# A change to a kernel

A Trainium2 kernel in raw Bass. Each change is traced through the code before it is run; then its result is given, and at the end why.

## The inputs

From the reference program:

~~~python
D_MODEL = 1024
BATCH = 1
SEQ = 256
DEPTH = 1
CHUNK = 64
N_META = 16
BLOCK = math.gcd(N_META, CHUNK)
N_MIXERS = 2
N_LAYERS_A = (DEPTH + N_MIXERS - 1) // N_MIXERS
N_LAYERS_B = DEPTH // N_MIXERS
EPS = 1e-6
D_FF = 2816
A_HEADS = 8
A_DK = D_MODEL // 2 // A_HEADS
A_DV = D_MODEL // A_HEADS
A_CONV = 4
A_QK = A_HEADS * A_DK
A_V = A_HEADS * A_DV
A_COLS = 2 * A_QK + 2 * A_V + 2 * A_HEADS
B_HEADS = 8
B_DK = 128
B_DV = D_MODEL // B_HEADS
B_F = B_HEADS * B_DK
B_I = B_HEADS * B_DV
B_COLS = 2 * B_F + 2 * B_I
DEPTH_2 = 2
HEAD_DIM = 64
N_ATT_HEADS = 8
ATT_WIDTH = N_ATT_HEADS * HEAD_DIM
N_CONV_GROUPS = 8
CONV_WIDTH = 512
MIX_WIDTH = ATT_WIDTH + CONV_WIDTH
IN_COLS = 4 * ATT_WIDTH + 4 * CONV_WIDTH
CONV_K = 3
DILATED_CONFIGS = ((128, 1), (512, 4), (2048, 16))
NUM_BUCKETS = 32
MAX_DISTANCE = 1024
Q_BLOCK = 128
_drawn_inputs = setup_inputs
def setup_inputs(seed=0):
    out = dict(first_inputs(seed))
    for name, value in second_inputs(seed + 1).items():
        if name != "x":
            out[name + "_2"] = value
    return out
def setup_inputs(seed=0):
    import zlib
    import numpy as np
    out = dict(_drawn_inputs(seed))
    spreads = {}
    factors = {'a_conv_b': 3.932, 'rel_bias_2': 3.425, 'post_norm_g_2': 4.11}
    for name, (base, spread) in spreads.items():
        noise = np.random.default_rng([zlib.crc32(name.encode()), seed]).standard_normal(out[name].shape)
        drawn = base * np.exp(spread * noise) if base else spread * noise
        out[name] = __import__('jax').numpy.asarray(drawn.astype(out[name].dtype))
    for name, factor in factors.items():
        out[name] = (out[name] * factor).astype(out[name].dtype)
    return out
~~~

## The kernel

This version passes the check below. Parts that the changes do not touch are left out, as marked.

~~~python
from contextlib import ExitStack
import numpy as np
import concourse.bass as bass
from concourse import mybir
F32 = mybir.dt.float32
F32R = mybir.dt.float32r
ALU = mybir.AluOpType
ACT = mybir.ActivationFunctionType
AX_X = mybir.AxisListType.X
P = 128
D = 1024
KT = D // P
S = 256
NMETA = 16
T = S + NMETA
DFF = 2816
NF = DFF // P
NH = 8
EPS = 1e-6
# ... lines 20 to 33 left out
V_C = V_CW2 + 24
V_GB = V_C + 8
NVEC = V_GB + 2
C_ID = 0
# ... lines 38 to 58 left out
    mult = (np.abs(rel) <= 64).astype(np.float64) + (rel % 4 == 0) + (rel % 16 == 0)
# ... lines 60 to 65 left out
        self.handle, self.count, self.at = handle, 0, {}
def tick(signal, event):
    signal.count += 1
    signal.at[event] = signal.count
    return signal.handle, 1
# ... lines 71 to 76 left out
def build(nc, xT, wst, wada, vec, cst, tab, rb, outT):
    ctx = ExitStack()
    with ctx:
        def sb(name, shape, dt=F32, c=ctx):
            return c.enter_context(nc.sbuf_tensor(name, shape, dt))
        NRAW, NW, NADR = 5, 5, 3
# ... lines 83 to 85 left out
        hT = sb("hT", [P, KT, T])
        u1 = sb("u1", [P, KT, T], F32R)
        u2 = sb("u2", [P, KT, T], F32R)
# ... lines 89 to 92 left out
        hyg = sb("hyg", [P, 2, T])
        wts = sb("wts", [P, 24])
        dz = sb("dz", [P, 256], F32R)
        sums = sb("sums", [P, 12])
# ... lines 97 to 102 stand in the diff
        gh = sb("gh", [P, 24])
        cact = sb("cact", [P, KT])
        mod = sb("mod", [P, 48])
# ... lines 106 to 110 left out
        rst = sb("rst", [P, 4])
        eps3 = sb("eps3", [P, 4])
        eps0 = sb("eps0", [P, 4])
        Bt = sb("Bt", [P, NH, 384])
        rbs = sb("rbs", [NH, 32])
        ps = ctx.enter_context(nc.psum_tensor("ps", [P, 8, 512], F32))
# ... lines 117 to 119 left out
        for n in (T, S):
# ... lines 121 to 128 left out
            if ax is None:
                ax = ExitStack()
                zp = sb("zp", [P, 2, T + 3], F32, ax)
                cv = sb("cv", [P, 2, T], F32, ax)
                qkA = sb("qk", [P, 8, T], F32, ax)
                vT = sb("vT", [P, 2, T], F32, ax)
                Vs = sb("Vs", [P, 3, NH, 130], F32, ax)
                SW = sb("SW", [P, 4, 640], F32, ax)
                ytm = sb("ytm", [P, 3, 2, P], F32, ax)
                og = sb("og", [P, NH, S], F32, ax)
# ... lines 139 to 149 left out
        qk, Vt, sg, Sb, PT, st_, at_, cu, cw_, m1, m2 = ([] for _ in range(11))
# ... lines 151 to 164 left out
        ident = cs[:, C_ID:C_ID + 128]
        ones = cs[:, C_ONE:C_ONE + 128]
        mk = cs[:, C_MASK:C_MASK + 272]
        r0 = tmp[:, 2, :]
# ... lines 169 to 173 left out
        gi, fx_, t1, t2, Fc, on = (g8[:, i, :] for i in range(6))
# ... lines 175 to 177 left out
        C_F, C_A, C_L = (0, 99), 66, (165, 205)
        NTOK, OFF = {"f0": T, "a": S, "f1": S, "l0": S}, {"f0": 0, "a": 16, "f1": 16, "l0": 16}
# ... lines 180 to 184 left out
        def tok_tiles(n):
            return [(0, 128), (128, 256)] + ([(256, 272)] if n == T else [])
# ... lines 187 to 196 left out
        def norm_gain(i, k):
            return vc[:, V_NG + 8 * i + k:V_NG + 8 * i + k + 1]
        def tap_of(l, tap, j):
            return vc[:, V_CW2 + 12 * l + 4 * tap + j:V_CW2 + 12 * l + 4 * tap + j + 1]
        def a_tap(tap, j):
            return vc[:, V_CW + 8 * tap + j:V_CW + 8 * tap + j + 1]
        signals = []
        def signal(name):
            signals.append(Signal(ctx.enter_context(nc.semaphore(name))))
            return signals[-1]
        s_raw = [signal(f"raw_landed{i}") for i in range(NRAW)]
        s_adr = [signal(f"adr_landed{i}") for i in range(NADR)]
        s_x = [signal(f"x_landed{i}") for i in range(4)]
        s_vec, s_cst, s_msk, s_fold = signal("vec_landed"), signal("cst_landed"), signal("msk_landed"), signal("fold_landed")
# ... lines 211 to 223 stand in the diff
        s_zero, s_cv, s_gate, s_acol, s_swm, s_swd, s_den, s_og = signal("zp_zeroed"), signal("conv_tap"), signal("gate_step"), signal("acol_made"), signal("sw_masked"), signal("sw_weighted"), signal("den_step"), signal("og_times_y")
        s_sb, s_max, s_rec, s_cu, s_tap, s_fin = signal("sb_made"), signal("max_made"), signal("rec_made"), signal("cu_zeroed"), signal("tap_made"), signal("out_made")
        s_eps, s_one, s_xacc, s_pow, s_bias, s_accy, s_accg = signal("eps_set"), signal("ones_set"), signal("x_sq_added"), signal("pow_made"), signal("bias_row"), signal("sq_added"), signal("sqg_added")
        s_hp, s_pad, s_nrm, s_m2, s_cp = signal("h_added_pool"), signal("pads_set"), signal("p_normalised"), signal("m2_made"), signal("conv_gated")
# ... lines 228 to 230 left out
        def at(s, event):
            return s.at.get(event, 1) if counting[0] else s.at[event]
        def read(key):
            b, k = bank[key]
            return s_bank[b].handle, k
        def reading(key):
            return s_bank[bank[key][0]].handle, 1
        def bank_of(key):
            return bank[key][0]
        def tensor(e):
            rot, spare, uses = [0], [], [0] * 8
            def place(key, b=None):
                if b is None:
                    b = spare.pop() if spare else rot[0] % 4
                    rot[0] += b < 4
                if uses[b]:
                    e.wait_ge(s_bank[b].handle, uses[b])
                uses[b] += 1
                bank[key] = (b, uses[b])
                return b
# ... lines 251 to 265 left out
            def dense(count):
                for _ in range(count):
                    e.matmul(ps[:, 4, 0:256], dz[:, 0:128], dz[:, :], start=True, stop=True)
# ... lines 269 to 271 left out
            def head(keys, c, x1, x2, n, high, low, order=range(KT), fill=6, hook=None):
                e.wait_ge(s_split.handle, c + len(keys))
                b_ = [place(key) for key in keys]
                dense(fill)
                for i, kt in enumerate(order):
                    if hook:
                        hook(i)
                    o = kt * P
                    last = i == KT - 1
                    e.wait_ge(*high(kt))
                    if last:
                        e.wait_ge(*low(kt))
                        for j, b in enumerate(b_):
                            m = products(ps[:, b, 0:n], c + j, kt, x1[:, kt, :], x2[:, kt, :], False, True)
                            m.then_inc(*tick(s_proj, keys[j]))
                            last_of[c + j] = keys[j]
                        break
                    for j, b in enumerate(b_):
                        e.matmul(ps[:, b, 0:n], w1[:, (c + j) % NW, o:o + P], x1[:, kt, :], start=i == 0, stop=False)
                        e.matmul(ps[:, b, 0:n], w2[:, (c + j) % NW, o:o + P], x1[:, kt, :], start=False, stop=False)
                    e.wait_ge(*low(kt))
                    for j, b in enumerate(b_):
                        e.matmul(ps[:, b, 0:n], w1[:, (c + j) % NW, o:o + P], x2[:, kt, :], start=False, stop=False)
                if len(keys) == 4:
                    spare.append(7)
# ... lines 297 to 302 left out
            def spread(key, b, n, col):
                b = place(key, b)
                for j, (a, z) in enumerate(sum_tiles(n)):
                    m = e.transpose(ps[:, b, a:z], col[0:z - a, j:j + 1].broadcast_to([z - a, P]),
                                    cs[0:z - a, C_ID:C_ID + z - a])
                m.then_inc(*tick(s_spread, key))
            def u_of(s):
                return (lambda k: (s_u1.handle, at(s_u1, (s, k)))), (lambda k: (s_u2.handle, at(s_u2, (s, k))))
# ... lines 311 to 316 left out
            def first_stage():
                x1, x2 = u1[:, :, :], u2[:, :, :]
# ... lines 319 to 392 left out
            def mixer_out(s, c, x1, x2, high, low, order, hook=None):
                keys = [("out", s, j) for j in range(KT)]
# ... lines 395 to 413 left out
            def both_scales(s, n, rows_of_gains=False):
                if rows_of_gains:
                    gain_rows(0)
                    dense(1)
                e.wait_ge(s_pow.handle, at(s_pow, ("r1", s)))
                spread(("r1", s), 6, n, rst)
                if rows_of_gains:
                    gain_rows(1)
                    dense(3)
                else:
                    dense(6)
                e.wait_ge(s_pow.handle, at(s_pow, ("r2", s)))
                spread(("r2", s), 5, n, rst2)
            def gain_rows(half):
                b = place(("grow", half))
                e.wait_ge(s_G.handle, at(s_G, ("GP", 1)))
                for j in range(4):
                    k = 4 * half + j
                    m = e.transpose(ps[:, b, 128 * j:128 * j + 128], GP2[:, 1, k:k + 1].broadcast_to([P, P]), ident)
                m.then_inc(*tick(s_grow, half))
# ... lines 434 to 439 stand in the diff
                    for j, (a, z) in enumerate(tok_tiles(T)):
                        m = e.transpose(ps[0:z - a, b, 128 * j:128 * j + 128], vT[:, h % 2, a:z], ident)
                    m.then_inc(*tick(s_vtr, h))
                def gate_block(h):
                    block(("og", h), c + 17 + h, x1[:, :, 16:T], x2[:, :, 16:T], S)
                def weights(k):
                    e.wait_ge(s_gate.handle, at(s_gate, "nM"))
                    b = place(("mask", k), 4)
# ... lines 448 to 451 left out
                    m.then_inc(*tick(s_mask, k))
                    e.wait_ge(s_qkA.handle, at(s_qkA, 4 + k))
# ... lines 454 to 460 left out
                    m.then_inc(*tick(s_score, ("a", k)))
                def sums_over_keys(h):
                    e.wait_ge(*read(("score", h)))
                    if h == NH - 1:
                        e.wait_ge(*read(("vt", h)))
                    b = place(("num", h), None if h < NH - 2 else 5 + 2 * (h % 2))
                    for t, parts in enumerate(((0, 256), (128, 384, 512))):
                        for j, o in enumerate(parts):
                            m = e.matmul(ps[:, b, 130 * t:130 * t + 129], SW[:, h % 4, o:o + 128], Vs[:, j, h, 0:129],
                                         start=j == 0, stop=j == len(parts) - 1, skip_group_check=True)
                    m.then_inc(*tick(s_num, h))
                def output(h):
                    e.wait_ge(*read(("num", h)))
                    b = place(("y", h), 6)
                    for t in range(2):
# ... lines 476 to 485 stand in the diff
                b = place(("gt",), 6)
                for j, (a, z) in enumerate(tok_tiles(T)):
                    e.transpose(ps[0:z - a, b, 8 * j:8 * j + 8], t1[:, a:z], cs[0:8, C_ID:C_ID + 8])
# ... lines 489 to 491 left out
                m.then_inc(*tick(s_gtr, 0))
# ... lines 493 to 509 left out
            def second_stage():
                x1, x2 = u1[:, :, 0:S], u2[:, :, 0:S]
# ... lines 512 to 514 left out
                def spread_scale(i):
                    if i == KT // 2:
                        e.wait_ge(s_pow.handle, at(s_pow, ("r2", "a")))
                        spread(("r2", "a"), 5, S, rst2)
                keys = [("in", 1, i) for i in range(2 * NF)]
# ... lines 520 to 522 left out
            def attention(l):
                x1, x2 = u1[:, :, 0:S], u2[:, :, 0:S]
# ... lines 525 to 551 left out
                keys = [("qk", l, j) for j in range(8)]
# ... lines 553 to 578 left out
            def token_outputs():
# ... lines 580 to 597 left out
                early = KT - NW
# ... lines 599 to 603 left out
                        last_of[c + i] = ("tok", i, 1, 1)
                rows_of_h(0)
                for i in range(early, KT):
                    products_of(i, 1)
# ... lines 608 to 614 stand in the diff
            both_scales("f1", S)
            attention(0)
            mixer_out("l0", C_L[0] + 32, m1[0], m2[0], lambda k: (s_m1.handle, at(s_m1, (0, k))),
                      lambda k: (s_m2.handle, at(s_m2, (0, k))), ORDER)
            both_scales("l0", S, True)
            attention(1)
            token_outputs()
        def scalar(e):
            made = [0]
            def split_to(c):
                while made[0] <= min(c, NCHUNK - 1):
                    k = made[0]
                    made[0] += 1
                    e.wait_ge(s_raw[k % NRAW].handle, 16 * (k // NRAW + 1))
                    if k >= NW:
                        e.wait_ge(s_proj.handle, at(s_proj, last_of[k - NW]))
                    e.copy(w1[:, k % NW, :], raw[:, k % NRAW, :]).then_inc(*tick(s_upper, k))
            def proj(key):
                e.wait_ge(s_proj.handle, at(s_proj, key))
            def out_of(key, n=S):
                return ps[:, bank_of(key), 0:n]
# ... lines 636 to 698 left out
            def mixer_out(s, c):
                for j in range(KT):
# ... lines 701 to 710 left out
                    e.mul(y, src, gain).then_inc(*reading(key))
            def gain_rows():
                for half in range(2):
                    e.wait_ge(s_grow.handle, at(s_grow, half))
                    e.copy(grow[:, 512 * half:512 * half + 512], ps[:, bank_of(("grow", half)), :]).then_inc(
                        *reading(("grow", half)))
            def normalised(s, n, shift):
                for k in range(KT):
                    e.wait_ge(*(read(("r2", s)) if k == KT - 1 else (s_tmp.handle, at(s_tmp, (s, k)))))
                    nxt = {"f0": "a", "f1": "l0", "l0": "l1"}[s]
                    if shift is None:
                        e.copy(u1[:, k, 0:n], tmp[:, k % 4, 0:n]).then_inc(*tick(s_u1, (nxt, k)))
                    else:
                        e.activation(u1[:, k, 0:n], tmp[:, k % 4, 0:n], ACT.Identity, bias=shift(k)).then_inc(
# ... lines 725 to 747 stand in the diff
                    if j == 3:
                        e.wait_ge(s_gact.handle, at(s_gact, "abs"))
                        e.activation(t2, t1, ACT.Exp, scale=-1.0).then_inc(*tick(s_gact, "exp"))
                        e.wait_ge(s_gact.handle, at(s_gact, "exp"))
                        e.activation(t1, t2, ACT.Ln, bias=cs[0:8, C_ONE:C_ONE + 1]).then_inc(*tick(s_gact, "ln"))
                    e.wait_ge(s_cv.handle, at(s_cv, (j, 2)))
                    e.activation(qkA[:, j, :], cv[:, i, :], ACT.Silu, bias=vc[:, V_CB + j:V_CB + j + 1]).then_inc(
                        *tick(s_qkA, j))
                e.wait_ge(s_acol.handle, at(s_acol, "acol"))
                e.activation(emc[:, :, :], ps[:, 6, 32:48].rearrange("p (t h) -> p t h", h=8), ACT.Exp,
# ... lines 758 to 765 stand in the diff
                        e.wait_ge(*(read(("mask", k)) if i else (s_swm.handle, at(s_swm, h))))
                        for j, (_, o, ta, te, np_) in enumerate(COL):
                            w = SW[0:np_, h % 4, o:o + te - ta]
                            m = e.activation(w, w, ACT.Exp, bias=acol[0:np_, j, h:h + 1])
                        m.then_inc(*tick(s_sw, h))
                def sums_over_keys(h):
# ... lines 772 to 774 left out
                    b = bank_of(("num", h))
                    e.mul(ytm[:, h % 3, 0, :], ps[:, b, 0:128], den[:, h % 3, 2:3])
                    m = e.mul(ytm[:, h % 3, 1, :], ps[:, b, 130:258], den[:, h % 3, 3:4])
                    m.then_inc(*reading(("num", h)))
                def output(h):
                    e.wait_ge(*read(("y", h)))
                    e.copy(y1[:, h, :], og[:, h, :]).then_inc(*tick(s_y1, h))
# ... lines 782 to 787 stand in the diff
                    if 0 < h < NH - 2:
                        output(h - 1)
                    sums_over_keys(h)
                    if h % 2 == 0 and h < NH - 2:
                        weights(h // 2 + 1)
                for h in (5, 6, 7):
# ... lines 794 to 803 stand in the diff
                    proj(key)
                    if before:
                        e.wait_ge(*read(before))
                    e.activation(cw_[l][:, 4, :], out_of(key), ACT.Tanh, scale=0.5).then_inc(*tick(s_tanh, key))
                def split_mix(k, src):
                    e.copy(m1[l][:, k, :], src).then_inc(*tick(s_m1, (l, k)))
                split_to(c + NW - 1)
                for j in range(8):
                    if j > 3:
                        split_to(c + j + NW - 1)
                    proj(("qk", l, j))
                    b = bank_of(("qk", l, j))
                    e.copy(qk[l][:, j, :], ps[:, b, S - 1::-1] if j < 4 else ps[:, b, 0:S]).then_inc(*reading(("qk", l, j)))
# ... lines 817 to 834 left out
                for i in range(21):
# ... lines 836 to 853 left out
                    elif p_ == 0:
                        proj(key)
                        if k > 1:
                            e.wait_ge(*read(("g", l, i - 3)))
                        e.copy(cw_[l][:, 0, :], out_of(key)).then_inc(*reading(key))
            def token_outputs():
                split_to(NCHUNK - 1)
                for t in range(2):
                    for hf in range(2):
                        proj(("tok", KT - 1, t, hf))
                        e.activation(ygf[:, 1024 * t + 512 * hf:1024 * t + 512 * hf + 512], ps[:, bank_of(("tok", t, hf)), :],
                                     ACT.Square, scale=1.0 / 32,
                                     accum_out=st4[:, 2 * t + hf:2 * t + hf + 1]).then_inc(*tick(s_osq, (t, hf)))
            def shift_of(l):
                return lambda k: mod[:, 24 * l + k:24 * l + k + 1]
# ... lines 869 to 877 stand in the diff
            ffn_out(1, "f1", S)
            normalised("f1", S, shift_of(0))
            attention(0)
# ... lines 881 to 883 left out
            normalised("l0", S, shift_of(1))
            attention(1)
            token_outputs()
        def vector(e):
            made, added = [0], [0]
            def split_to(c):
                while made[0] <= min(c, NCHUNK - 1):
                    k = made[0]
                    made[0] += 1
                    e.wait_ge(s_upper.handle, k + 1)
                    e.tensor_tensor(w2[:, k % NW, :], raw[:, k % NRAW, :], w1[:, k % NW, :].bitcast(F32),
                                    ALU.subtract).then_inc(*tick(s_split, k))
            def proj(key):
                e.wait_ge(s_proj.handle, at(s_proj, key))
            def out_of(key, n=S):
                return ps[:, bank_of(key), 0:n]
# ... lines 900 to 973 left out
                e.tensor_copy(msh[:, 0:3], sst[:, 0:3]).then_inc(*tick(s_stat, ("msh", "x")))
                e.tensor_scalar(eps0[:, 0:3], sst[:, 0:3], EPS, None, ALU.mult).then_inc(*tick(s_stat, ("eps", "x")))
                split_to(6)
                e.wait_ge(s_spread.handle, at(s_spread, ("r1", "x")))
                e.tensor_copy(r0, ps[:, 6, 0:T]).then_inc(*reading(("r1", "x")))
# ... lines 979 to 1035 left out
            def first_scale(s, n, eps_of):
                tt = sum_tiles(n)
                e.wait_ge(s_colsum.handle, at(s_colsum, ("sum", s) if s[0] == "f" else ("sq", s, 7)))
                if eps_of is None:
                    m = e.tensor_scalar(sst[:, 0:2], ps[:, 7, 0:4:2], EPS, None, ALU.add)
                else:
                    m = e.tensor_tensor(sst[:, 0:2], ps[:, 7, 0:4:2], eps_of[:, 0:2], ALU.add)
                    if n == T:
                        m = e.tensor_tensor(sst[0:16, 2:3], ps[0:16, 7, 4:5], eps_of[0:16, 2:3], ALU.add)
                m.then_inc(*tick(s_stat, ("sst", s)))
                e.wait_ge(s_stat.handle, at(s_stat, ("sst", s)))
                e.reciprocal(inv[:, 0:len(tt)], sst[:, 0:len(tt)]).then_inc(*tick(s_stat, ("inv", s)))
                e.wait_ge(s_stat.handle, at(s_stat, ("inv", s)))
                for j, (a, z) in enumerate(tt):
                    m = e.tensor_scalar(msq[0:z - a, j:j + 1], ps[0:z - a, 7, 2 * j + 1:2 * j + 2], inv[0:z - a, j:j + 1],
                                        msh[0:z - a, j:j + 1], ALU.mult, ALU.add)
                m.then_inc(*reading(("sum", s)))
            def second_scale(s, n):
                tt = sum_tiles(n)
                e.wait_ge(s_pow.handle, at(s_pow, ("r1", s)))
                e.wait_ge(s_colsum.handle, at(s_colsum, ("sumc", s)))
                e.wait_ge(*read(("sum", s)))
                for j, (a, z) in enumerate(tt):
                    m = e.tensor_scalar(msq[0:z - a, j:j + 1], ps[0:z - a, 5, j:j + 1], rst[0:z - a, j:j + 1],
                                        msq[0:z - a, j:j + 1], ALU.mult, ALU.add)
                m.then_inc(*reading(("sumc", s)))
                e.wait_ge(*read(("sumc", s)))
                e.tensor_scalar(msh[:, 0:len(tt)], msq[:, 0:len(tt)], EPS, None, ALU.max).then_inc(*tick(s_stat, ("max", s)))
            def scaled(s, k, n):
                m = e.tensor_tensor(yg[:, k, 0:n], yg[:, k, 0:n], ps[:, 6, 0:n], ALU.mult)
                if k == KT - 1:
                    m.then_inc(*reading(("r1", s)))
                else:
                    m.then_inc(*tick(s_scaled, (s, k)))
            def h_added(s, k, n):
                h = hT[:, k, OFF[s]:OFF[s] + n]
                e.wait_ge(s_scaled.handle, at(s_scaled, (s, k)))
                e.tensor_tensor(h, h, yg[:, k, 0:n], ALU.add).then_inc(*tick(s_hd, (s, k)))
            def normalised(s, nxt, n, gain, shift, eps_of):
# ... lines 1075 to 1086 left out
                for k in range(KT):
# ... lines 1088 to 1094 left out
                    if k == 0:
                        e.wait_ge(s_spread.handle, at(s_spread, ("r2", s)))
                    if k in (0, 4):
                        e.wait_ge(s_hd.handle, at(s_hd, (s, k)))
                    else:
                        e.wait_ge(s_hp.handle, at(s_hp, (s, k)))
                    m = e.scalar_tensor_tensor(tmp[:, k % 4, 0:n], hT[:, k, OFF[s]:OFF[s] + n], gain(k), ps[:, 5, 0:n],
                                               ALU.mult, ALU.mult)
                    if k == KT - 1:
                        m.then_inc(*reading(("r2", s)))
                    else:
                        m.then_inc(*tick(s_tmp, (s, k)))
                    if k:
                        lower(k - 1)
# ... lines 1109 to 1121 stand in the diff
                        e.tensor_scalar(fx_, fx_, vc[0:8, V_GB + 1:V_GB + 2], None, ALU.add).then_inc(*tick(s_gate, "f"))
                    elif stage == 2:
                        e.wait_ge(s_gact.handle, at(s_gact, "ln"))
                        e.scalar_tensor_tensor(t2, fx_, 0.0, t1, ALU.min, ALU.subtract).then_inc(*tick(s_gate, "lf"))
                        e.memset(on, 1.0).then_inc(*tick(s_gate, "on"))
                        e.wait_ge(s_gate.handle, at(s_gate, "on"))
                        e.tensor_tensor_scan(Fc, on, t2, 0.0, ALU.mult, ALU.add).then_inc(*tick(s_gate, "F"))
                        e.wait_ge(s_gate.handle, at(s_gate, "F"))
                        e.tensor_tensor(t1, gi, Fc, ALU.subtract).then_inc(*tick(s_gate, "a"))
                        e.wait_ge(s_gate.handle, at(s_gate, "a"))
                        e.tensor_tensor_scan(t2, on, t1, 0.0, ALU.mult, ALU.max).then_inc(*tick(s_gate, "M"))
                    elif stage == 3:
                        e.wait_ge(s_gate.handle, at(s_gate, "M"))
                        e.tensor_scalar(rows[:, 0, :], t2[:, 16:T], -1.0, None, ALU.mult).then_inc(*tick(s_gate, "-M"))
                        e.tensor_tensor(rows[:, 1, :], Fc[:, 16:T], t2[:, 16:T], ALU.add).then_inc(*tick(s_gate, "m"))
                        e.memset(nM3[:, :].bitcast(F32), 0.0).then_inc(*tick(s_gate, "0"))
                        e.wait_ge(s_gate.handle, at(s_gate, "0"))
                        e.tensor_copy(nM3[0:8, :], rows[:, 0, :]).then_inc(*tick(s_gate, "hi"))
                        e.wait_ge(s_gate.handle, at(s_gate, "hi"))
                        e.tensor_tensor(rows[:, 2, :], rows[:, 0, :], nM3[0:8, :].bitcast(F32), ALU.subtract).then_inc(
                            *tick(s_gate, "rest"))
                        e.wait_ge(s_gate.handle, at(s_gate, "rest"))
                        e.tensor_copy(nM3[32:40, :], rows[:, 2, :])
                        e.tensor_copy(hi_[:, :], rows[:, 2, :]).then_inc(*tick(s_gate, "mid"))
                        e.wait_ge(s_gate.handle, at(s_gate, "mid"))
# ... lines 1147 to 1174 stand in the diff
                e.tensor_copy(acol[:, 0:2, :], ps[:, 6, 0:16].rearrange("p (j h) -> p j h", h=8))
                e.tensor_copy(acol[0:16, 2, :], ps[0:16, 6, 16:24]).then_inc(*tick(s_acol, "acol"))
                e.wait_ge(*read(("gt",)))
                e.tensor_scalar(emc[:, :, :], emc[:, :, :], 2.0, None, ALU.mult).then_inc(*tick(s_acol, "emc"))
                def weights(k):
                    e.wait_ge(s_mask.handle, at(s_mask, k))
                    for i in range(2):
# ... lines 1182 to 1187 left out
                        m.then_inc(*(reading(("mask", k)) if i else tick(s_swm, h)))
                def weighted(k):
                    e.wait_ge(s_score.handle, at(s_score, ("a", k)))
# ... lines 1191 to 1197 left out
                def denominators(h):
# ... lines 1199 to 1205 left out
                    if h > 2:
                        e.wait_ge(*read(("num", h - 3)))
                    e.reciprocal(den[:, h % 3, 2:4], d).then_inc(*tick(s_den, (h, 2)))
                def output(h):
                    e.wait_ge(s_ytr.handle, at(s_ytr, h))
                    e.scalar_tensor_tensor(og[:, h, :], og[:, h, :], 1.0, ps[:, 6, 0:S], ALU.add, ALU.mult).then_inc(
                        *reading(("y", h)))
                    if h:
                        lower(h - 1)
                def lower(h):
# ... lines 1216 to 1229 stand in the diff
                    if h % 2 == 0 and h < NH - 2:
                        weights(h // 2 + 1)
                        weighted(h // 2 + 1)
                for h in (5, 6, 7):
                    output(h)
# ... lines 1235 to 1261 stand in the diff
                e.memset(cu[l][:, 0:1], 0.0)
                e.memset(cu[l][:, S + 1:S + 2], 0.0).then_inc(*tick(s_cu, l))
                e.wait_ge(s_cu.handle, at(s_cu, l))
                def scores(k):
                    e.wait_ge(s_score.handle, at(s_score, (l, k)))
                    if l == 0 and k == 0:
                        e.wait_ge(s_btile.handle, 16 * NH)
                    for i in range(2):
# ... lines 1270 to 1274 left out
                        e.scalar_tensor_tensor(Sb[l][:, x, 1, :], ps[:, b, S:2 * S], 0.125, Bt[:, h, 128:384], ALU.mult,
                                               ALU.add).then_inc(*reading(("s", l, h)))
                        e.wait_ge(*read(("s", l, h)))
# ... lines 1278 to 1330 left out
            def token_outputs():
                split_to(NCHUNK - 1)
                for t in range(2):
                    gy = [ygf[:, 1024 * t + 512 * hf:1024 * t + 512 * hf + 512] for hf in range(2)]
                    def weighed_half(hf):
                        e.wait_ge(s_osq.handle, at(s_osq, (t, hf)))
                        e.tensor_tensor(gy[hf], ps[:, bank_of(("tok", t, hf)), :], grow[:, 512 * hf:512 * hf + 512],
                                        ALU.mult).then_inc(*reading(("tok", t, hf)))
                    e.wait_ge(*read(("grow", 1)))
                    weighed_half(0)
                    e.wait_ge(s_osq.handle, at(s_osq, (t, 1)))
                    e.scalar_tensor_tensor(sst[:, t:t + 1], st4[:, 2 * t:2 * t + 1], EPS, st4[:, 2 * t + 1:2 * t + 2],
                                           ALU.add, ALU.add).then_inc(*tick(s_stat, ("tok", t)))
                    weighed_half(1)
                    e.wait_ge(s_pow.handle, at(s_pow, ("tok", t)))
                    e.wait_ge(s_hrow.handle, at(s_hrow, t))
                    for hf in range(2):
                        e.wait_ge(*read(("tok", t, hf)))
                        e.scalar_tensor_tensor(gy[hf], gy[hf], rst[:, t:t + 1], ps[:, 4 + 2 * t + hf, :], ALU.mult,
                                               ALU.add).then_inc(*tick(s_fin, (t, hf)))
# ... lines 1351 to 1359 stand in the diff
            layer_gains(1)
            attention(0)
            split_to(C_L[0] + 36)
            mixer_out("l0", C_L[0] + 32)
            normalised("l0", "l1", S, lambda k: G2[:, 1, k:k + 1], lambda k: mod[:, 24 + k:25 + k], None)
            attention(1)
            token_outputs()
        def gpsimd(e):
            def first_input():
                e.memset(eps3[:, :], -0.5).then_inc(*tick(s_eps, 0))
                e.memset(msh[:, :], 1.0).then_inc(*tick(s_one, "msh"))
# ... lines 1371 to 1375 left out
                e.tensor_tensor(rst[:, :], sst[:, :], eps3[:, :], ALU.pow).then_inc(*tick(s_one, "rst"))
# ... lines 1377 to 1382 left out
                e.tensor_tensor(rst[:, 0:3], sst[:, 0:3], eps3[:, 0:3], ALU.pow).then_inc(*tick(s_pow, ("r1", "x")))
# ... lines 1384 to 1402 left out
            def first_power(s, n):
                nt = len(sum_tiles(n))
                e.wait_ge(s_stat.handle, at(s_stat, ("sst", s)))
                e.tensor_tensor(rst[:, 0:nt], sst[:, 0:nt], eps3[:, 0:nt], ALU.pow).then_inc(*tick(s_pow, ("r1", s)))
            def second_power(s, n):
                nt = len(sum_tiles(n))
                e.wait_ge(s_stat.handle, at(s_stat, ("max", s)))
                e.tensor_tensor(rst2[:, 0:nt], msh[:, 0:nt], eps3[:, 0:nt], ALU.pow).then_inc(*tick(s_pow, ("r2", s)))
            def h_added(s, n, ks):
                for k in ks:
                    h = hT[:, k, OFF[s]:OFF[s] + n]
                    e.wait_ge(*(read(("r1", s)) if k == KT - 1 else (s_scaled.handle, at(s_scaled, (s, k)))))
                    e.tensor_tensor(h, h, yg[:, k, 0:n], ALU.add).then_inc(*tick(s_hp, (s, k)))
            def boundary(s, n):
                first_power(s, n)
                second_power(s, n)
                h_added(s, n, (1, 2, 3, 5, 6, 7))
            def attention(l):
# ... lines 1421 to 1426 left out
                def split_mix(k, src):
                    e.wait_ge(s_m1.handle, at(s_m1, (l, k)))
                    e.tensor_tensor(m2[l][:, k, :], src, m1[l][:, k, :].bitcast(F32), ALU.subtract).then_inc(
                        *tick(s_m2, (l, k)))
                for i in range(21):
# ... lines 1432 to 1438 left out
                    if 4 <= i < 20 and p_ == 3:
                        e.wait_ge(*read(("g", l, i)))
                        e.tensor_tensor(cw_[l][:, 2, :], cw_[l][:, 2, :], cw_[l][:, 3, :], ALU.mult).then_inc(
                            *tick(s_cp, (l, k - 1)))
# ... lines 1443 to 1450 stand in the diff
            e.memset(SW[:, :, 512:640], 0.0).then_inc(*tick(s_pad, "SW"))
            e.wait_ge(s_pad.handle, at(s_pad, "SW"))
            e.memset(Vs[:, :, :, 128:129], 2.0).then_inc(*tick(s_pad, "last"))
            first_power("a", S)
            h_added("a", S, (2,))
            second_power("a", S)
            h_added("a", S, (3, 5, 6, 7))
            squares("f1", S)
            boundary("f1", S)
# ... lines 1460 to 1462 left out
            for t in range(2):
                e.wait_ge(s_stat.handle, at(s_stat, ("tok", t)))
                e.tensor_tensor(rst[:, t:t + 1], sst[:, t:t + 1], eps3[:, t:t + 1], ALU.pow).then_inc(*tick(s_pow, ("tok", t)))
# ... lines 1466 to 1594 left out
~~~

## The check

Each version is built for the chip and then run in the instruction-level simulator with its race detector on. The run must end, and the outputs must be finite and agree with the reference within bounds. A version can fail by a data race, a semaphore race, a deadlock, NaN or inf, wrong values, a read of memory that it has not written, or a refusal by the build. The simulator fills memory that was never written with NaN and refuses most reads of bytes that still belong to an earlier tile.

## Change 1, to the kernel above

~~~diff
--- before.py
+++ after.py
@@ -97,6 +97,7 @@
         msh = sb("msh", [P, 4])
         msq = sb("msq", [P, 4])
         rst2 = sb("rst2", [P, 4])
+        rv = sb("rv", [P, 4])
         tmp = sb("tmp", [P, 4, T])
         vc = sb("vc", [P, NVEC])
         cs = sb("cs", [P, NCONST])
@@ -211,13 +212,13 @@
         s_tab, s_rb, s_brow, s_btile = signal("tab_landed"), signal("rb_landed"), signal("bias_stored"), signal("bias_landed")
         s_out = signal("out_stored")
         s_proj, s_colsum, s_spread, s_ada = signal("proj_done"), signal("colsum_done"), signal("spread_done"), signal("ada_summed")
-        s_vtr, s_gtr, s_mask, s_score = signal("v_transposed"), signal("gates_transposed"), signal("mask_spread"), signal("scores_done")
+        s_vtr, s_rvtr, s_gtr, s_mask, s_score = signal("v_transposed"), signal("scale_transposed"), signal("gates_transposed"), signal("mask_spread"), signal("scores_done")
         s_num, s_ytr, s_ptr, s_val = signal("numerators_done"), signal("y_transposed"), signal("p_transposed"), signal("values_done")
         s_grow, s_hrow = signal("gain_rows_done"), signal("h_rows_done")
         s_bank = [signal(f"bank{b}_read") for b in range(8)]
         s_upper, s_u1, s_h1, s_si = signal("w1_made"), signal("u1_made"), signal("h1_made"), signal("silu_made")
         s_sq, s_sqg, s_tanh, s_y1, s_m1 = signal("sq_made"), signal("sqg_made"), signal("tanh_made"), signal("y1_made"), signal("m1_made")
-        s_zp, s_qkA, s_gact, s_sw, s_exp, s_osq = signal("zp_copied"), signal("qk_made"), signal("log_gate"), signal("sw_exp"), signal("exp_made"), signal("out_squared")
+        s_cvm, s_qkA, s_gact, s_sw, s_exp, s_osq = signal("cv_begun"), signal("qk_made"), signal("log_gate"), signal("sw_exp"), signal("exp_made"), signal("out_squared")
         s_split, s_u2, s_h2, s_y2 = signal("w2_made"), signal("u2_made"), signal("h2_made"), signal("y2_made")
         s_dz, s_wts, s_cact, s_gh, s_first, s_acc, s_part, s_mod = signal("dz_made"), signal("wts_made"), signal("cact_made"), signal("gh_made"), signal("x_squares"), signal("ada_added"), signal("ada_folded"), signal("mod_made")
         s_hy, s_stat, s_scaled, s_hd, s_tmp, s_G = signal("hy_made"), signal("norm_step"), signal("y_scaled"), signal("h_added_dve"), signal("tmp_made"), signal("gains_made")
@@ -434,6 +435,19 @@
             def mlstm():
                 x1, x2 = u1[:, :, :], u2[:, :, :]
                 c = C_A
+                dense(4)
+                e.wait_ge(s_pow.handle, at(s_pow, ("r1", "f0")))
+                spread(("r1", "f0"), 6, T, rst)
+                def spread_scale(i):
+                    if i == KT // 2:
+                        e.wait_ge(s_pow.handle, at(s_pow, ("r2", "f0")))
+                        spread(("r2", "f0"), 5, T, rst2)
+                def scale_columns():
+                    b = place(("rv",), 6)
+                    e.wait_ge(*read(("r2", "f0")))
+                    for j, (a, z) in enumerate(tok_tiles(T)):
+                        m = e.transpose(ps[0:z - a, b, 128 * j:128 * j + 128], r0[:, a:z], ident)
+                    m.then_inc(*tick(s_rvtr, 0))
                 def v_transpose(h):
                     e.wait_ge(*read(("v", h)))
                     b = place(("vt", h), None if h >= NH - 2 else 4 + h % 2)
@@ -476,10 +490,12 @@
                         m = e.transpose(ps[:, b, 128 * t:128 * t + 128], ytm[:, h % 3, t, :], ident)
                     m.then_inc(*tick(s_ytr, h))
                 keys = [("gates",)] + [(x, j) for j in range(8) for x in ("qk", "v")]
-                head(keys[:3], c, x1, x2, T, *u_of("a"))
+                head(keys[:3], c, x1, x2, T, *u_of("a"), hook=spread_scale)
                 for j in range(8):
                     if j:
                         block(("qk", j), c + 1 + 2 * j, x1, x2, T)
+                        if j == 1:
+                            scale_columns()
                         block(("v", j), c + 2 + 2 * j, x1, x2, T)
                         v_transpose(j - 1)
                 e.wait_ge(s_gate.handle, at(s_gate, "m"))
@@ -608,7 +624,6 @@
                 rows_of_h(1)
             first_stage()
             ffn_out(0, "f0", T)
-            both_scales("f0", T)
             mlstm()
             second_stage()
             ffn_out(1, "f1", S)
@@ -725,23 +740,31 @@
                             *tick(s_u1, (nxt, k)))
             def mlstm():
                 c = C_A
+                def v_scaled(h):
+                    b = bank_of(("vt", h))
+                    e.wait_ge(s_vtr.handle, at(s_vtr, h))
+                    if h == 0:
+                        e.wait_ge(s_pad.handle, at(s_pad, "last"))
+                        e.wait_ge(*read(("rv",)))
+                    for j, n in enumerate((P, P, NMETA)):
+                        m = e.mul(Vs[0:n, j, h, 0:128], ps[0:n, b, 128 * j:128 * j + 128], rv[0:n, j:j + 1])
+                    m.then_inc(*reading(("vt", h)))
                 e.wait_ge(s_zero.handle, 1)
                 split_to(c + NW - 1)
                 for j in range(8):
                     i = j % 2
                     if j:
                         split_to(c + 1 + 2 * j + NW - 1)
-                    proj(("qk", j))
-                    if j > 1:
-                        e.wait_ge(s_cv.handle, at(s_cv, (j - 2, 2)))
-                    e.copy(zp[:, i, 3:3 + T], out_of(("qk", j), T)).then_inc(*tick(s_zp, j))
-                    e.mul(cv[:, i, :], out_of(("qk", j), T), a_tap(3, j)).then_inc(*reading(("qk", j)))
+                    e.wait_ge(*read(("qk", j)))
+                    e.mul(cv[:, i, :], zp[:, i, 3:3 + T], a_tap(3, j)).then_inc(*tick(s_cvm, j))
                     if j:
                         split_to(c + 2 + 2 * j + NW - 1)
                     proj(("v", j))
                     if j > 1:
                         e.wait_ge(s_vtr.handle, at(s_vtr, j - 2))
                     e.copy(vT[:, i, :], out_of(("v", j), T)).then_inc(*reading(("v", j)))
+                    if j:
+                        v_scaled(j - 1)
                     if j == 2:
                         e.wait_ge(s_gate.handle, at(s_gate, "f"))
                         e.activation(t1, fx_, ACT.Abs).then_inc(*tick(s_gact, "abs"))
@@ -758,8 +781,8 @@
                              scale=-1.0).then_inc(*reading(("gt",)))
                 def gate_block(h):
                     split_to(c + 17 + h + NW - 1)
-                    proj(("og", h))
-                    e.activation(og[:, h, :], out_of(("og", h)), ACT.Tanh, scale=0.5).then_inc(*reading(("og", h)))
+                    e.wait_ge(*read(("og", h)))
+                    e.activation(og[:, h, :], og[:, h, :], ACT.Tanh, scale=0.5).then_inc(*tick(s_tanh, ("og", h)))
                 def weights(k):
                     for i in range(2):
                         h = 2 * k + i
@@ -782,6 +805,7 @@
                 gate_block(0)
                 weights(0)
                 gate_block(1)
+                v_scaled(7)
                 for h in range(NH):
                     if h < NH - 2:
                         gate_block(h + 2)
@@ -794,10 +818,10 @@
                     output(h)
                 split_to(c + 29)
                 mixer_out("a", c + 25)
-            def weighed():
+            def weighed(s, nxt, n, g):
                 for k in range(KT):
-                    e.wait_ge(*((s_hd.handle, at(s_hd, ("a", k))) if k in (0, 1, 4) else (s_hp.handle, at(s_hp, ("a", k)))))
-                    e.mul(u1[:, k, 0:S], hT[:, k, 16:16 + S], norm_gain(4, k)).then_inc(*tick(s_u1, ("f1", k)))
+                    e.wait_ge(*((s_hd.handle, at(s_hd, (s, k))) if k in (0, 1, 4) else (s_hp.handle, at(s_hp, (s, k)))))
+                    e.mul(u1[:, k, 0:n], hT[:, k, OFF[s]:OFF[s] + n], norm_gain(g, k)).then_inc(*tick(s_u1, (nxt, k)))
             def attention(l):
                 c = C_L[l]
                 def tanh_of(key, before):
@@ -869,9 +893,9 @@
             first_input()
             ffn_in(0, T)
             ffn_out(0, "f0", T)
-            normalised("f0", T, None)
+            weighed("f0", "a", T, 2)
             mlstm()
-            weighed()
+            weighed("a", "f1", S, 4)
             split_to(C_F[1] + NW - 1)
             e.wait_ge(s_spread.handle, at(s_spread, ("r1", "a")))
             ffn_in(1, S)
@@ -1109,13 +1133,14 @@
                 lower(KT - 1)
             def mlstm():
                 c = C_A
-                e.wait_ge(s_spread.handle, at(s_spread, ("r2", "f0")))
                 e.memset(zp[:, :, 0:3], 0.0).then_inc(*tick(s_zero, 0))
-                split_to(c + NW - 1)
                 proj(("gates",))
+                e.wait_ge(*read(("r2", "f0")))
                 b = bank_of(("gates",))
-                e.tensor_scalar(gi, ps[0:8, b, 0:T], vc[0:8, V_GB:V_GB + 1], None, ALU.add).then_inc(*tick(s_gate, "i"))
-                e.tensor_copy(fx_, ps[32:40, b, 0:T]).then_inc(*reading(("gates",)))
+                e.tensor_tensor(gi, ps[0:8, b, 0:T], r0[0:8, :], ALU.mult).then_inc(*tick(s_gate, "zi"))
+                e.tensor_tensor(fx_, ps[32:40, b, 0:T], r0[32:40, :], ALU.mult).then_inc(*reading(("gates",)))
+                e.wait_ge(s_gate.handle, at(s_gate, "zi"))
+                e.tensor_scalar(gi, gi, vc[0:8, V_GB:V_GB + 1], None, ALU.add).then_inc(*tick(s_gate, "i"))
                 def log_gates(stage):
                     if stage == 0:
                         e.wait_ge(*read(("gates",)))
@@ -1147,28 +1172,27 @@
                         e.tensor_tensor(nM3[64:72, :], rows[:, 2, :], hi_[:, :].bitcast(F32), ALU.subtract)
                         e.wait_ge(s_msk.handle, 16)
                         e.tensor_copy(e3[:, :], cs[0:72, C_E3:C_E3 + 8]).then_inc(*tick(s_gate, "nM"))
-                def v_copied(h):
-                    b = bank_of(("vt", h))
-                    e.wait_ge(s_vtr.handle, at(s_vtr, h))
-                    if h == 0:
-                        e.wait_ge(s_pad.handle, at(s_pad, "last"))
-                    e.tensor_copy(Vs[:, 0:2, h, 0:128], ps[:, b, 0:256].rearrange("p (j v) -> p j v", v=128))
-                    e.tensor_copy(Vs[0:16, 2, h, 0:128], ps[0:16, b, 256:384]).then_inc(*reading(("vt", h)))
                 for j in range(8):
                     i = j % 2
                     if j:
                         split_to(c + 1 + 2 * j + NW - 1)
-                    e.wait_ge(s_zp.handle, at(s_zp, j))
+                    proj(("qk", j))
+                    if j > 1:
+                        e.wait_ge(s_cv.handle, at(s_cv, (j - 2, 2)))
+                    e.tensor_tensor(zp[:, i, 3:3 + T], out_of(("qk", j), T), r0, ALU.mult).then_inc(*reading(("qk", j)))
+                    if j == 1:
+                        e.wait_ge(s_rvtr.handle, 1)
+                        e.tensor_copy(rv[:, 0:2], ps[:, 6, 0:256:128])
+                        e.tensor_copy(rv[0:16, 2:3], ps[0:16, 6, 256:257]).then_inc(*reading(("rv",)))
                     for tap in range(3):
                         if tap == 0:
-                            e.wait_ge(*read(("qk", j)))
+                            e.wait_ge(s_cvm.handle, at(s_cvm, j))
                         else:
                             e.wait_ge(s_cv.handle, at(s_cv, (j, tap - 1)))
                         e.scalar_tensor_tensor(cv[:, i, :], zp[:, i, tap:tap + T], a_tap(tap, j), cv[:, i, :], ALU.mult,
                                                ALU.add).then_inc(*tick(s_cv, (j, tap)))
                     if j:
                         split_to(c + 2 + 2 * j + NW - 1)
-                        v_copied(j - 1)
                     if 2 <= j < 6:
                         log_gates(j - 2)
                 e.wait_ge(s_gtr.handle, 1)
@@ -1216,14 +1240,19 @@
                     e.wait_ge(s_y1.handle, at(s_y1, h))
                     e.tensor_tensor(y2[:, h, :], og[:, h, :], y1[:, h, :].bitcast(F32), ALU.subtract).then_inc(
                         *tick(s_y2, h))
+                def gate_scaled(h):
+                    proj(("og", h))
+                    e.tensor_tensor(og[:, h, :], out_of(("og", h)), r0[:, 16:T], ALU.mult).then_inc(*reading(("og", h)))
                 split_to(c + 17 + NW - 1)
+                gate_scaled(0)
                 weights(0)
                 weighted(0)
                 split_to(c + 18 + NW - 1)
-                v_copied(7)
+                gate_scaled(1)
                 for h in range(NH):
                     if h < NH - 2:
                         split_to(c + 19 + h + NW - 1)
+                        gate_scaled(h + 2)
                     if 0 < h < NH - 2:
                         output(h - 1)
                     denominators(h)
@@ -1235,27 +1264,31 @@
                 lower(7)
                 split_to(c + 29)
                 mixer_out("a", c + 25)
-            def weighed():
-                first_scale("a", S, None)
-                e.wait_ge(s_spread.handle, at(s_spread, ("r1", "a")))
-                e.wait_ge(*read(("out", "a", KT - 1)))
+            def weighed(s, nxt, n, g, c, eps_of):
+                first_scale(s, n, eps_of)
+                e.wait_ge(s_spread.handle, at(s_spread, ("r1", s)))
+                e.wait_ge(*read(("out", s, KT - 1)))
                 for k in range(-1, KT):
                     if k < KT - 1:
-                        scaled("a", k + 1, S)
+                        scaled(s, k + 1, n)
                         if k + 1 in (0, 1, 4):
-                            h_added("a", k + 1, S)
+                            h_added(s, k + 1, n)
                     if k < 0:
                         continue
-                    e.wait_ge(s_u1.handle, at(s_u1, ("f1", k)))
-                    e.scalar_tensor_tensor(u2[:, k, 0:S], hT[:, k, 16:16 + S], norm_gain(4, k), u1[:, k, 0:S].bitcast(F32),
-                                           ALU.mult, ALU.subtract).then_inc(*tick(s_u2, ("f1", k)))
+                    e.wait_ge(s_u1.handle, at(s_u1, (nxt, k)))
+                    e.scalar_tensor_tensor(u2[:, k, 0:n], hT[:, k, OFF[s]:OFF[s] + n], norm_gain(g, k),
+                                           u1[:, k, 0:n].bitcast(F32), ALU.mult, ALU.subtract).then_inc(*tick(s_u2, (nxt, k)))
                     if k == 1:
-                        second_scale("a", S)
-                        e.wait_ge(s_stat.handle, at(s_stat, ("max", "a")))
-                        e.tensor_scalar(eps0[:, 0:2], msh[:, 0:2], EPS, None, ALU.mult).then_inc(*tick(s_stat, ("eps", "a")))
-                split_to(C_F[1] + NW - 1)
-                e.wait_ge(s_spread.handle, at(s_spread, ("r2", "a")))
-                e.tensor_copy(r0[:, 0:S], ps[:, 5, 0:S]).then_inc(*reading(("r2", "a")))
+                        second_scale(s, n)
+                        if s == "a":
+                            e.wait_ge(s_stat.handle, at(s_stat, ("max", "a")))
+                            e.tensor_scalar(eps0[:, 0:2], msh[:, 0:2], EPS, None, ALU.mult).then_inc(
+                                *tick(s_stat, ("eps", "a")))
+                split_to(c + NW - 1)
+                e.wait_ge(s_spread.handle, at(s_spread, ("r2", s)))
+                if s == "a":
+                    e.wait_ge(*read(("og", NH - 1)))
+                e.tensor_copy(r0[:, 0:n], ps[:, 5, 0:n]).then_inc(*reading(("r2", s)))
             def attention(l):
                 c = C_L[l]
                 split_to(c + 11 + NW - 1)
@@ -1351,9 +1384,9 @@
             first_input()
             ffn_in(0, T)
             ffn_out(0, "f0", T)
-            normalised("f0", "a", T, lambda k: norm_gain(2, k), None, eps0)
+            weighed("f0", "a", T, 2, C_A, eps0)
             mlstm()
-            weighed()
+            weighed("a", "f1", S, 4, C_F[1], None)
             ffn_in(1, S)
             ffn_out(1, "f1", S)
             normalised("f1", "l0", S, lambda k: G2[:, 0, k:k + 1], lambda k: mod[:, k:k + 1], eps0)
@@ -1443,8 +1476,11 @@
             first_input()
             bias_rows()
             squares("f0", T)
-            boundary("f0", T)
-            e.wait_ge(s_spread.handle, at(s_spread, ("r2", "f0")))
+            first_power("f0", T)
+            h_added("f0", T, (2,))
+            second_power("f0", T)
+            h_added("f0", T, (3, 5, 6, 7))
+            e.wait_ge(s_spread.handle, at(s_spread, ("r1", "f0")))
             e.wait_ge(s_zero.handle, 1)
             e.memset(Vs[:, 2, :, :], 0.0).then_inc(*tick(s_pad, "V"))
             e.memset(SW[:, :, 256:368], 0.0)
~~~

### Trace

1. Hunks in order.
 - `rv` [P,4] is added.
 - Semaphore `s_rvtr` is added, and `s_zp` becomes `s_cvm`.
 - PE `mlstm`: `dense(4)`, the r1 spread to bank 6, the r2 spread to bank 5 from a hook, `scale_columns` in bank 6, and `head` with the hook. `both_scales("f0", T)` is dropped.
 - ACT `mlstm`: `v_scaled` is added, `cv` is made from `zp`, and tanh runs in place on `og`.
 - ACT `weighed` takes arguments and replaces `normalised("f0", ...)`.
 - DVE `mlstm`: the r2 wait and the first `split_to` go, gates and `zp` are multiplied by `r0`, `rv` is copied, `v_copied` goes, and `gate_scaled` is added.
 - DVE `weighed` takes arguments and now contains `split_to(c + NW - 1)`.
 - Pool: `boundary("f0", T)` is opened into parts, and it waits on the r1 spread instead of r2.

2. Memory for `rv`. It adds 16 bytes per partition, so no sum is needed. PE writes three transposes of `r0[:, a:z]` into bank 6 at columns 0, 128 and 256. Every partition of `r0` holds the same row after the spread, so column 0 of each transpose is the scale per token. DVE copies `ps[:, 6, 0:256:128]`, then `ps[0:16, 6, 256:257]`. ACT multiplies with `rv[0:n, j:j + 1]` for n = 128, 128, 16, so it reads only written parts. The order is held by `e.wait_ge(s_rvtr.handle, 1)` and `e.wait_ge(*read(("rv",)))`.

3. Bank 6 order. r1 f0 is released by `scaled` at k = 7. The `rv` placement waits for that through `uses[6]`, and `gt` then waits for the `rv` release. The `rv` copies on DVE need `qk1` and the transposes only. PE issues `scale_columns` after block qk1, before v1. No cycle is met here. Bank 5: r2 f0 is released by the `r0` copy, before `vt` 1 is placed there.

4. Engine legality. `gi` takes PSUM partitions 0:8 and `r0[0:8]`. `fx_` takes PSUM 32:40 and `r0[32:40]`. Each has one PSUM tensor input and one SBUF input. The Trainium skill's PSUM page limits a VectorE instruction to one tensor input from PSUM, which holds. `ps * r0` for `zp` and `og` is the same form. The second write of `gi` waits on "zi".

5. Values. `u1 + u2` is now `h * gain` without the token scale, so every product needs r. qk gets it in `zp`, the gates in `gi`/`fx_`, v through `rv`, and og through `r0[:, 16:T]`. The gate bias is added after the product. The numbers of the four paths are consistent.

6. `zp`, `cv` and `og` order. DVE writes `zp`, and ACT waits `read(("qk", j))` and makes `cv`. DVE waits `s_cvm`. Reuse of `zp` slot j - 2 waits `s_cv (j-2, 2)`, whose chain includes ACT's tap-3 read. DVE writes `og`, and ACT waits the bank read before the tanh. DVE's `output(h)` waits `s_ytr`, which follows ACT's `ytm` for h; ScalarE is strict FIFO and `gate_block(h)` comes earlier on it. The overwrite of `r0` at "a" waits `read(("og", 7))`.

7. The start of the stage on DVE. In `weighed("f0", "a", T, 2, C_A, eps0)`: `first_scale`, wait for the r1 spread, the k loop, `second_scale` at k = 1, then `split_to(c + NW - 1)` with c = 66, thus chunks up to 70. The r2 wait and the `r0` copy come next. Only after that does `mlstm` reach `e.memset(zp[:, :, 0:3], 0.0).then_inc(*tick(s_zero, 0))`.
 The k loop: Pool adds h for 2, 3, 5, 6, 7. `second_power` waits "max", produced at k = 1, after `scaled(2)`. ACT's `weighed` supplies `u1` per k. This loop runs to its end.

8. Question: can DVE finish that `split_to(70)`? For each k it executes `e.wait_ge(s_upper.handle, k + 1)`, so chunk 70 needs `s_upper` >= 71. `s_upper` is incremented only in ACT's `split_to`. ACT's order after `ffn_out(0, "f0", T)` is `weighed("f0", "a", T, 2)`, which holds no split, then `mlstm`, whose first instructions are
 `e.wait_ge(s_zero.handle, 1)`
 `split_to(c + NW - 1)`.
 `s_zero` becomes 1 only at the DVE memset of step 7, which is behind DVE's own `split_to(70)`. Before the change DVE did the memset first and `split_to(c + NW - 1)` after it, so ACT was released. Now the two waits face each other.

9. The only way out is that ACT made chunk 70 already, inside `ffn_out(0)`. Those lines are left out. What is printed bounds it. Chunk 70 reuses the slot of chunk 65, because `last_of[k - NW]` is `last_of[65]`, and chunk 65 is the last chunk of the first feed-forward (C_F[0] = 0, C_A = 66). ACT could issue it only behind the wait for the last `out` product.
 The visible idiom never does that. Item i is preceded by `split_to(c + i + NW - 1)`: `split_to(c + 1 + 2 * j + NW - 1)`, `split_to(c + 17 + h + NW - 1)`, and `split_to(c + 29)` before `mixer_out("a", c + 25)`. Item 65 then gives at most 69. The following stage begins with its own `split_to(C + NW - 1)`, as at C_F[1] after ACT's `weighed("a", ...)`. With 69 made, `s_upper` stops at 70 and DVE waits for 71.

10. Effect on the others. ACT stands at `s_zero`. PE reaches the hook at i = 4 if chunks 66 to 68 were split, and waits in `head` otherwise. `e.wait_ge(*read(("r2", "f0")))` in `scale_columns` cannot be met, since the `r0` copy follows the blocked split. Pool waits on `s_zero` too. Nothing raises it.

11. Pool's weaker wait on the r1 spread before the `Vs`/`SW` memsets: `e.wait_ge(s_zero.handle, 1)` still follows, and that memset follows DVE's r2 wait. No race is seen there.

12. Weighing. Data paths, scales and bank uses close in the printed lines. The one fault is the DVE/ACT cycle over `s_upper` and `s_zero`. It is certain on every schedule unless the unseen ACT `ffn_out` splits through chunk 70. The expected outcome is a hang at the start of the mLSTM stage, with a pass as the alternative.

Verdict before the run: it deadlocks (chance of passing: 35 in 100).

### Result

The version deadlocked.

~~~text
DeadlockException: Deadlock detected!
simulate(): machine quiescent with 26 timeline(s) still parked — deadlock:
  core 0 I-11269: parked on SemWait { wait: SyncWait { sync_type: semaphore, id: 177, ant_name: Some("zp_zeroed"), wait_mode: sem_ge_imm, wait_value: Some(1), wait_reg: None }, receive_overhead_ns: 35 }
  core 0 I-257: parked on SemWait { wait: SyncWait { sync_type: semaphore, id: 159, ant_name: Some("w2_made"), wait_mode: sem_ge_imm, wait_value: Some(71), wait_reg: None }, receive_overhead_ns: 0 }
  core 0 I-2634: parked on SemWait { wait: SyncWait { sync_type: semaphore, id: 141, ant_name: Some("bank5_read"), wait_mode: sem_ge_imm, wait_value: Some(2), wait_reg: None }, receive_overhead_ns: 29 }
[cut]
~~~

## Trying a fix

Steps 7 to 9 found this cycle: `zp_zeroed` stays below 1 and `w2_made` below 71, because `weighed` puts `split_to(70)` before the memset. `bank5_read` 2 fits step 10's wait in `scale_columns`. The memset must come first; the split belongs after it, in `mlstm`.

~~~diff
--- before.py
+++ after.py
@@ -1135,4 +1135,5 @@
                 c = C_A
                 e.memset(zp[:, :, 0:3], 0.0).then_inc(*tick(s_zero, 0))
+                split_to(c + NW - 1)
                 proj(("gates",))
                 e.wait_ge(*read(("r2", "f0")))
@@ -1285,5 +1286,6 @@
                             e.tensor_scalar(eps0[:, 0:2], msh[:, 0:2], EPS, None, ALU.mult).then_inc(
                                 *tick(s_stat, ("eps", "a")))
-                split_to(c + NW - 1)
+                if s == "a":
+                    split_to(c + NW - 1)
                 e.wait_ge(s_spread.handle, at(s_spread, ("r2", s)))
                 if s == "a":
~~~

The r2 spread needs only chunks 66 to 68 in `head`, so the `r0` copy and the memset no longer depend on chunk 70. ACT then passes `s_zero` and makes it, and DVE follows. The memset still follows the r2 spread, as in the passing kernel. The remaining risk is a fault hidden later in the stage, such as left-out scratch sharing `r0` or the bank order around `vt` 7; the printed order shows neither. Chance of passing: 80 in 100.

The patched version passed the check.

The run confirms that the cycle is gone and that no fault was hidden behind it in the simulator; the patched version was not run on a chip. The patch cures the fault: at f0 the memset again precedes `split_to(c + NW - 1)`. Nothing usable is given up at f0, since ScalarE cannot make chunk 70 before the memset. At "a" the split keeps its place before the `r0` copy.

## Why change 1 failed

The rule that decides the case comes from the code: each engine executes its own stream in order, so an increment placed behind a wait cannot release the engine that must satisfy that wait, if that engine waits for the increment before it makes what the wait needs. Before the change VectorE's memset stood ahead of its split, and this let ScalarE go on to make chunk 70. A chip would hang too, since each wait precedes the other's increment.

The trace in hindsight. The forecast was right. Step 8 decided it, pairing `s_upper` >= 71 with `s_zero` >= 1, and it holds. The printed part of the message shows `zp_zeroed` and `w2_made`, the signal that VectorE's `split_to` raises. VectorE's own wait on `w1_made`, which is `s_upper`, is not in the printed part and is read from the code. Recounted: 66 + 5 - 1 = 70, made at count 71; item 65 gives 65 + 4 = 69, count 70.

Step 9 rested on left-out `ffn_out` lines and an inferred idiom. The deadlock settles that chunk 70 was not made there. It also fits step 10: `head` needed 66 + 3 = 69 and block qk1 needed 70, so TensorE could reach `scale_columns`. One word of step 3 is false: the `rv` copies do not need qk1 and the transposes "only". On VectorE they also stand behind `split_to(c + 1 + 2 * j + NW - 1)`, which is chunk 73 at j = 1, and in the failing version behind the blocked split as well. With that correction, the patched version's pass supports steps 2 to 6 and 11 in the simulator.

To carry over. When a change moves a split or wait into an earlier stage function, list for that engine which increments now come after it, and check that the other engine does not wait for one of them before it makes what the moved wait needs.
